# A change to a kernel

A Trainium2 kernel in raw Bass. Each change is traced through the code before it is run; then its result is given, and at the end why.

## The inputs

From the reference program:

~~~python
D_MODEL = 1024
BATCH = 1
SEQ = 512
DEPTH = 2
HEAD_DIM = 64
FOX_HEADS = 8
NSA_HEADS = 8
NSA_KV_HEADS = 2
NSA_GROUP = NSA_HEADS // NSA_KV_HEADS
CMP_BLOCK = 32
CMP_STRIDE = 16
CMP_HIDDEN = 4 * HEAD_DIM
SEL_BLOCK = 64
SEL_TOPK = 16
WINDOW = 512
Q_BLOCK = 128
ROPE_THETA = 500000.0
ROPE_DIM = HEAD_DIM // 4
D_FF = 4 * D_MODEL
RMS_EPS = 1e-6
FORGET_BIAS_INIT = 3.0
FORCE_SCORE = 1e6
NEG_BIG = -1e30
FOX_W = FOX_HEADS * HEAD_DIM
NSA_W = NSA_HEADS * HEAD_DIM
KV_W = NSA_KV_HEADS * HEAD_DIM
SPLITS = (FOX_W, FOX_W, FOX_W, FOX_HEADS, NSA_W, 6 * KV_W, 3 * NSA_HEADS, D_MODEL, D_MODEL)
D_IN = sum(SPLITS)
GRID_W = 64
ROPE_THETA_2 = 10000.0
EPS = 1e-6
PLE_DIM = 256
MLA_HEADS = 8
MLA_Q_LORA = 256
MLA_KV_LORA = 128
MLA_NOPE = 64
MLA_ROPE = 32
MLA_V = 64
GLA_HEADS = 4
GLA_DK = 64
GLA_DV = 128
GLA_GATE_RANK = 16
GLA_GATE_NORM = 16.0
GLA_CHUNK = 64
GQA_HEADS = 16
GQA_KV_HEADS = 4
GQA_HEAD_DIM = 64
N_EXPERTS = 16
EC_CAPACITY_FACTOR = 2
EXPERT_FF = 1024
def setup_inputs(seed=0):
    out = dict(first_inputs(seed))
    for name, value in second_inputs(seed + 1).items():
        if name != "x":
            out[name + "_2"] = value
    return out
def setup_inputs(seed=0):
    import zlib
    import numpy as np
    out = dict(_drawn_inputs(seed))
    spreads = {}
    factors = {'norm_mix': 5.205,
     'b_forget': 3.276,
     'cmp_pos': 8.0,
     'cmp_b1': 8.0,
     'cmp_b2': 6.051,
     'norm_mlp': 3.282,
     'mla_q_norm_2': 8.0,
     'mla_kv_norm_2': 8.0,
     'gla_gate_b_fwd_2': 8.0,
     'gla_gate_w_bwd_2': 3.178,
     'gla_gate_b_bwd_2': 8.0,
     'gla_norm_2': 8.0,
     'gqa_q_norm_2': 8.0,
     'gqa_k_norm_2': 8.0,
     'ple_gate_b_2': 8.0}
    for name, (base, spread) in spreads.items():
        noise = np.random.default_rng([zlib.crc32(name.encode()), seed]).standard_normal(out[name].shape)
        drawn = base * np.exp(spread * noise) if base else spread * noise
        out[name] = __import__('jax').numpy.asarray(drawn.astype(out[name].dtype))
    for name, factor in factors.items():
        out[name] = (out[name] * factor).astype(out[name].dtype)
    return out
~~~

## The kernel

This version passes the check below. Parts that the changes do not touch are left out, as marked.

~~~python
from contextlib import ExitStack, contextmanager
import itertools
import numpy as np
import concourse.bass as bass
from concourse import mybir
F32 = mybir.dt.float32
F32R = mybir.dt.float32r
U32 = mybir.dt.uint32
ALU = mybir.AluOpType
ACT = mybir.ActivationFunctionType
AX = mybir.AxisListType
P = 128
T = 512
TT = T // P
D = 1024
DC = D // P
BANK = 512
NB = 8
RING = 4
# ... lines 20 to 24 left out
DEPTH = 2
# ... lines 26 to 30 left out
D_FF = 4096
# ... lines 32 to 35 left out
NE = 16
CAP = 2 * T // NE
# ... lines 38 to 40 left out
EVEN = dict(cq=0, ckv=256, kpe=384, gq=416, gk=672, gv=928, lr=1440, gr=1472)
SERIAL = itertools.count()
def sbuf(nc, name, shape, dt):
    return nc.sbuf_tensor(f"{name}_{next(SERIAL)}", shape, dt)
# ... lines 45 to 67 left out
def stage(nc, label, names, clear=()):
    with ExitStack() as ctx:
        sems = {n: ctx.enter_context(nc.semaphore(f"{label}_{n}_{next(SERIAL)}")) for n in names.split()}
        with nc.Block() as block:
            yield block, Names(**sems)
        for run in runs_of(list(sems.values()) + list(clear)):
            nc.sync.sem_clear(run)
        nc.all_engine_barrier(sem_only=True)
class Pair:
    def __init__(self, hi, lo):
        self.hi, self.lo = hi, lo
# ... lines 79 to 84 left out
class Ring:
    def __init__(self, nc, ctx):
        self.slots = ctx.enter_context(sbuf(nc, "w_ring", [P, RING, SLOT], F32))
        self.sets = [[ctx.enter_context(nc.semaphore(f"w_ready{a}{s}")) for s in range(RING)] for a in range(2)]
        self.now = 0
    def slot(self, t, kc, n=None):
        return self.slots[:, t % RING, 0:kc * n if n else SLOT].rearrange("p (k n) -> p k n", k=kc)
    def prefetch(self, eng, tiles, n=RING):
# ... lines 93 to 95 left out
def W(dram, kc, c0, n, row0=0):
    return dram[row0:row0 + kc * P, c0:c0 + n].rearrange("(k p) n -> p k n", p=P)
def out(rows, cols, mm, a=None, v=None, behind=0, run=None, bank=None, first=True, final=True, needs=None):
    return Names(rows=rows, cols=cols, mm=mm, a=a, v=v, behind=behind, run=run, bank=bank, first=first, final=final, needs=needs)
def tile(kc, n, load, outs, fence=False, raw=False):
    return Names(kc=kc, n=n, load=load, outs=outs, fence=fence, raw=raw)
def flips(C, src, dst, n=DC, loads=()):
    return Names(C=C, src=src, dst=dst, n=n, loads=list(loads), rms=None)
# ... lines 104 to 106 left out
    rows = norm_rows_of(ring)
    return Names(C=C, src=lambda i, j: rows[:, i, j * P:(j + 1) * P], dst=h, n=DC,
                 loads=[(gain, gain_dram.rearrange("(j p) -> p j", p=P))], rms=Names(gain=gain))
def beside(names, sp, pe, act, dve, pool, sp_after=()):
    return Names(names=names, sp=sp, pe=pe, act=act, dve=dve, pool=pool, sp_after=dict(sp_after))
def gemm(nc, label, ps, ring, tiles, pre=0, nxt=(), lead=None, also=(), side=None, banks=NB):
# ... lines 113 to 116 left out
    with ExitStack() as ctx:
        assert all(t.kc for t in tiles[:n_w])
# ... lines 119 to 131 left out
        bank = [k % banks if o.bank is None else o.bank for k, o in enumerate(outs)]
        before = [max((j for j in range(k) if bank[j] == bank[k] and (outs[j].a or outs[j].v)), default=None) for k in range(len(outs))]
        names = "out_done hi_done split evac_a evac_v chain_a chain_v loaded also flipped lead_hi lead_done"
        with stage(nc, label, f"{names} {side.names}" if side else names, clear=ready) as (block, s):
            s.update(done_a=done_a, done_v=done_v)
            @block.sync
            def _(sp):
                if side:
                    side.sp(sp, s)
                if lead and lead.loads:
                    with nc.allow_non_contiguous_dma("a gain is 4 KB"):
                        for dst, src in lead.loads:
                            sp.dma_start(dst, src).then_inc(s.loaded, 16)
                for n, t in enumerate(tiles[:n_w]):
                    if n < pre:
                        continue
                    if rms and n == 2:
                        sp.wait_ge(s.flipped, DC)
                    if n >= RING:
                        sp.wait_ge(s.split, n - RING + 1)
                        if tiles[n - RING].raw:
                            sp.wait_ge(s.out_done, last[n - RING])
                    for dst, src in t.load(ring.slot(n, t.kc, t.n)):
                        sp.dma_start(dst, src).then_inc(ready[n % RING], 16)
# ... lines 156 to 275 left out
                def _(pool):
                    side.pool(pool, s)
def fm(w, acts, c0, rows, ks, **evac):
    return out(rows, T, [m for j, k in enumerate(ks) for m in products(w[:, j, c0:c0 + rows], acts[:, k, :])], **evac)
def tm(w, acts, i, c0, cols, ks, **evac):
    return out(P, cols, [m for j, k in enumerate(ks) for m in products(acts[:, k, i * P:(i + 1) * P], w[:, j, c0:c0 + cols])], **evac)
def to(dst, eng, scale=1.0, func=ACT.Copy):
# ... lines 283 to 288 left out
        def _(act):
            for src, dst, scale in jobs:
                act.activation(dst.hi, src, ACT.Copy, scale=1.0 if scale is None else scale).then_inc(s.hi_done, 1)
        @block.vector
        def _(dve):
            for n, (src, dst, scale) in enumerate(jobs):
                dve.wait_ge(s.hi_done, n + 1)
                if scale is None:
                    ins = dve.tensor_tensor(dst.lo, src, dst.hi.bitcast(F32), ALU.subtract)
                else:
                    ins = dve.scalar_tensor_tensor(dst.lo, src, scale, dst.hi.bitcast(F32), ALU.mult, ALU.subtract)
                ins.then_inc(s.done, 1)
def flip_into(nc, label, ps, C, jobs):
    with stage(nc, label, "flipped evac_a evac_v") as (block, s):
        @block.tensor
        def _(pe):
            for n, (src, _) in enumerate(jobs):
                if n >= NB:
                    pe.wait_ge(s.evac_v if n % 2 else s.evac_a, (n - NB) // 2 + 1)
                for i in range(TT):
                    mm = pe.transpose(ps[:, n % NB, i * P:(i + 1) * P], src(i), C.ident[:, :])
                mm.then_inc(s.flipped, 1)
        @block.scalar
        def _(act):
            for n, (_, dst) in enumerate(jobs):
                if n % 2 == 0:
                    act.wait_ge(s.flipped, n + 1)
                    act.activation(dst, ps[:, n % NB, :], ACT.Copy).then_inc(s.evac_a, 1)
        @block.vector
        def _(dve):
            for n, (_, dst) in enumerate(jobs):
# ... lines 320 to 383 stand in the diff
def attention(nc, label, ps, C, groups, kind, oT, ring, nxt, cmp=None, scratch=None):
    units = [(g, i) for g in range(len(groups)) for i in range(TT)]
    nu = len(units)
# ... lines 387 to 402 left out
    with ExitStack() as ctx:
        def sb(name, shape):
            return ctx.enter_context(sbuf(nc, f"{label}_{name}", shape, F32))
        sets = 1 if kind == "causal" else 2
# ... lines 407 to 411 left out
        top, total, inv = (sb(n, [P, 8, 2]) for n in ("top", "total", "inv"))
# ... lines 413 to 417 left out
        with stage(nc, label, names) as (block, s):
            def landing(g, i):
                n = keys(i)
                src = ps[:, T_BANK:T_BANK + 2, :].rearrange("p b n -> p (b n)")[:, 0:2 * n]
# ... lines 422 to 428 left out
            def _(sp):
                ring.prefetch(sp, nxt, 2 if cmp else RING)
            @block.tensor
            def _(pe):
                def scores(u):
# ... lines 434 to 437 left out
                    banks = [ps[:, S_BANK + 2 * (u % 2) + a, :] for a in range(2)]
# ... lines 439 to 514 left out
            def _(act):
                def exponentials(u):
# ... lines 517 to 523 left out
                    for a in range(2):
                        act.activation(probs[:, u % (LAG + 1), a, 0:n], ps[:, S_BANK + 2 * (u % 2) + a, 0:n], ACT.Exp,
                                       bias=top[:, u % 8, a:a + 1], accum_out=total[:, u % 8, a:a + 1],
# ... lines 527 to 638 left out
            def _(pe):
                for n, (x, cos, sin) in enumerate(chunks):
                    if n >= NB:
                        pe.wait_ge(s.sined, n - NB + 1)
                    r, w = x.shape
                    pe.matmul(ps[0:r, n % NB, 0:w], perm[0:r, 0:r], x, start=True, stop=True).then_inc(s.swapped, 1)
            @block.gpsimd
            def _(pool):
                for n, (x, cos, sin) in enumerate(chunks):
                    pool.wait_ge(s.swapped, n + 1)
                    r, w = x.shape
                    pool.tensor_tensor(x, x, cos[0:r, 0:w], ALU.mult).then_inc(s.cosined, 1)
# ... lines 651 to 668 left out
    act_chain.link(act.activation(t, t, ACT.Exp, scale=-1.0))
    act.activation(t, t, ACT.Ln, bias=1.0).then_inc(dve_ready, 1)
def load(nc, label, pieces):
    with stage(nc, label, "landed") as (block, s):
        @block.sync
        def _(sp):
            with nc.allow_non_contiguous_dma("small tables"):
                for dst, src in pieces:
                    sp.dma_start(dst, src).then_inc(s.landed, 16)
            sp.wait_ge(s.landed, 16 * len(pieces))
# ... lines 679 to 682 left out
        def sb(name, shape, c=ctx):
            return c.enter_context(sbuf(nc, name, shape, F32))
        w_in = I["w_in"][l]
# ... lines 686 to 763 left out
        half = D_FF // 2
# ... lines 765 to 781 left out
        tiles = up_tiles[0] + down_tiles[0] + up_tiles[1] + down_tiles[1]
        ends = 2 * (ups + downs)
        tail = rms_beside(C, ring, x, lambda c, i: tmp[:, i, :] if c == 0 else norm_rows_of(ring)[:, i, 0:512], ends - downs // 2 - 4, ends - 4)
        gain = ctx.enter_context(sbuf(nc, "n2_tables", [P, DC], F32))
        gemm(nc, "mlp", ps, ring, tiles, 2, nxt, rms_flips(C, I["norm_mlp"][l], h, ring, gain[:, :]), side=tail)
def up_of(I, l, m):
    half = D_FF // 2
# ... lines 789 to 802 left out
    tiles = [tile(4, 512, lambda slot, name=name, c=c: [(slot, W(I[name][l], 4, 512 * c, 512))],
                  lambda w, m=m, c=c, evac=evac: [out(P, T, [q for k in range(4) for q in products(w[:, k, j * P:(j + 1) * P], oT_of[0][:, 4 * m + k, :])],
                                                      **evac(4 * c + j)) for j in range(4)])
             for c in range(2) for m, (name, evac) in enumerate((("w_o_fox", first), ("w_o_nsa", second)))]
    return tiles, mixed_of, oT_of
def residual_tiles(w, actT, chunks, add, row0=0, needs=None, pairwise=False):
    held, quarters = [], chunks // 4
    def piece(w, c, i, q, **more):
        return out(P, 512, [m for j in range(4) for m in products(actT[:, 4 * q + j, i * P:(i + 1) * P], w[:, j, :])],
                   bank=4 * c + i, first=(q == 0), needs=needs(q) if needs and c == 0 and i == 0 else None, **more)
# ... lines 813 to 823 left out
def added(x, alpha=None):
    def add(i, c):
        d = x[:, i, 512 * c:512 * c + 512]
        if alpha is None:
            return dict(v=lambda e, p, st: e.tensor_tensor(d, d, p, ALU.add))
        return dict(v=lambda e, p, st: e.scalar_tensor_tensor(d, d, alpha, p, ALU.mult, ALU.add))
# ... lines 830 to 832 left out
def rms_beside(C, ring, x, junk, front, back):
    rows, st = norm_rows_of(ring), C.norm_st
    SUMS, BIAS, STD = 0, 2, 3
# ... lines 836 to 858 left out
    rows, st = norm_rows_of(ring), C.norm_st
    with stage(nc, "n0", "squared std rstd scaled") as (block, s):
        @block.scalar
        def _(act):
            for i in range(TT):
                act.activation(rows[:, i, :], x[:, i, :], ACT.Square, accum_out=st[:, 0, i:i + 1]).then_inc(s.squared, 1)
                act.wait_ge(s.squared, i + 1)
                act.activation(st[:, 1, i:i + 1], st[:, 0, i:i + 1], ACT.Sqrt, scale=1.0 / D, bias=C.eps[:, :]).then_inc(s.std, 1)
        @block.vector
        def _(dve):
            for i in range(TT):
                dve.wait_ge(s.std, i + 1)
                dve.reciprocal(C.rstd[:, i:i + 1], st[:, 1, i:i + 1]).then_inc(s.rstd, 1)
                dve.wait_ge(s.rstd, i + 1)
                dve.tensor_scalar(rows[:, i, :], x[:, i, :], C.rstd[:, i:i + 1], None, ALU.mult).then_inc(s.scaled, 1)
# ... lines 874 to 884 left out
    rows = ctx.enter_context(sbuf(nc, f"{label}_rows", [P, 2, D], F32))
    stats = ctx.enter_context(sbuf(nc, f"{label}_stats", [P, TT, 2, 6], F32))
    st = ctx.enter_context(sbuf(nc, f"{label}_st", [P, TT, 4], F32))
    def sp(sp, s):
        for n, dram in enumerate((gain_dram, bias_dram)):
# ... lines 890 to 899 left out
    def finish(dve, s, i):
        d = x[:, i, :]
        dve.wait_ge(s.l_moments, i + 1)
        dve.wait_ge(s.l_rows, 32)
        dve.scalar_tensor_tensor(d, d, st[:, i, 0:1], rows[:, 0, :], ALU.subtract, ALU.mult).then_inc(s.l_less, 1)
        dve.wait_ge(s.l_std, i + 1)
        dve.reciprocal(st[:, i, 3:4], st[:, i, 2:3]).then_inc(s.l_less, 1)
        dve.wait_ge(s.l_less, 2 * i + 2)
        dve.scalar_tensor_tensor(d, d, st[:, i, 3:4], rows[:, 1, :], ALU.mult, ALU.add).then_inc(s.l_done, 1)
    def row(i, both=True):
        def go(dve, s):
            moments(dve, s, i)
            finish(dve, s, i)
        return go
# ... lines 914 to 921 left out
    def sb(name, shape):
        return ctx.enter_context(sbuf(nc, name, shape, F32))
# ... lines 924 to 927 left out
    rows = [(t.fb, I["b_forget"][l].rearrange("(h a) -> h a", a=1))]
# ... lines 929 to 966 left out
    fb, pos, w2k, w2v, b1, b2k, b2v = (small[n] for n in ("fb", "pos", "w2k", "w2v", "b1", "b2k", "b2v"))
# ... lines 968 to 971 left out
        for dst, src in ((cos, I["c_cos1"]), (sin, I["c_sin1"])):
            sp.dma_start(dst, src).then_inc(s.r_tables, 16)
    def load_small(sp, s):
        for dst, src in loads:
# ... lines 976 to 1102 left out
    side = beside(names, sp, {8: flip_gates, OUT_CMP: blocks_ready, OUT_GA + 1: flip_hidden, OUT_GA + 2: second_layer, OUT_GA + 4: swap_compressed},
                  {11: forget, 13: open_gates, OUT_CMP + 3: gelu_ready, OUT_GA: rotations_done, OUT_GA + 3: keep_keys, OUT_GB + 4: forget_done},
                  {6: rotate(0), 7: rotate(1), 9: make_blocks, 11: rotate(2), 13: rotate(3), 15: sum_logs, OUT_GA + 1: keep_hidden, OUT_GA + 3: keep_values, OUT_GA + 7: rotate_keys},
                  pool, {3: load_small, 6: swap_pair(0), 7: swap_pair(1), 8: swap_pair(2), 9: swap_pair(3)})
    side.update(kcmp=kcmp, vcmp=vcmp, h_tm=h_tm, blk=blk, b1=b1)
    return side
def sums_norm(nc, label, ps, C, jobs, add, back, ring=None, nxt=()):
# ... lines 1110 to 1116 left out
            def _(sp):
                if nxt:
                    ring.prefetch(sp, nxt)
            @block.scalar
            def _(act):
                for n, (x, _) in enumerate(jobs):
                    if n >= 4:
                        act.wait_ge(s.summed, n - 3)
                    act.activation(sq[:, n % 4, :], x, ACT.Square).then_inc(s.squared, 1)
                act.activation(back_r[:, :, :], back, ACT.Copy).then_inc(s.ones_ready, 1)
                act.wait_ge(s.summed, n_jobs)
                act.activation(r[:, 0, :], ps[0:m, 0, :], ACT.Sqrt, bias=C.eps[0:m, :]).then_inc(s.std, 1)
# ... lines 1129 to 1154 left out
        def sb(name, shape):
            return ctx.enter_context(sbuf(nc, name, shape, F32))
# ... lines 1157 to 1160 left out
            def _(pe):
                for c in range(2):
                    for d in range(2):
                        pe.matmul(ps[:, 2 * c + d, :], gw[:, d, c * P:(c + 1) * P], lr[:, :], start=True, stop=True).then_inc(s.z_done, 1)
            @block.scalar
            def _(act):
                ch = Chain(act, s.chain_a)
                for n in range(4):
                    act.wait_ge(s.z_done, n + 1)
                    ch.link(act.activation(la[:, n, :], ps[:, n, :], ACT.Identity, bias=gb[:, n % 2, n // 2:n // 2 + 1]))
                ch.link(act.activation(t[:, :, :], la[:, :, :], ACT.Abs))
                ch.link(act.activation(t[:, :, :], t[:, :, :], ACT.Exp, scale=-1.0))
                for n in range(4):
                    act.activation(t[:, n, :], t[:, n, :], ACT.Ln, bias=1.0).then_inc(s.log_ready, 1)
# ... lines 1175 to 1193 left out
        def sb(name, shape, dt=F32):
            return ctx.enter_context(sbuf(nc, name, shape, dt))
# ... lines 1196 to 1214 left out
            def _(act):
                act.activation(dec[:, :, :, :], tot[:, :, :, :], ACT.Exp)
                act.wait_ge(s.chain, len(jobs))
                for n, (c, d) in enumerate(jobs):
                    if n >= 2:
                        act.wait_ge(s.mixed, n - 1)
                    act.activation(ex[:, n % 2, 0, :], cum[:, c, d, :], ACT.Exp).then_inc(s.exped, 1)
                    act.activation(ex[:, n % 2, 1, :], cum[:, c, d, :], ACT.Exp, scale=-1.0).then_inc(s.exped, 1)
                    act.activation(ex[:, n % 2, 2, :], ku[:, c, d, :], ACT.Exp).then_inc(s.exped, 1)
        kut = cum[:, :, :, :]
        flip_into(nc, "gf", ps, C, [((lambda i, c=c, d=d: ku[:, c, d, i * P:(i + 1) * P]), kut[:, c, d, :]) for c, d in jobs])
        st = ring.slots[:, :, :].rearrange("p (a b) (n e) -> p a b n e", a=2, n=nch)
# ... lines 1227 to 1232 left out
            def _(sp):
                with nc.allow_non_contiguous_dma("small tables"):
                    sp.dma_start(gn[:, :], I["gla_norm_2"][0].rearrange("(a n) -> a n", a=1).broadcast_to([P, P])).then_inc(s.small_in, 16)
                    for d in range(2):
                        for h in range(4):
                            sp.dma_start(mask[:, d, h % 2, h // 2 * P:(h // 2 + 1) * P], I["c_gmask"][d]).then_inc(s.small_in, 16)
            @block.gpsimd
            def _(pool):
                pool.memset(ring.slots[:, :, :], 0.0).then_inc(s.zeroed, 1)
                pool.memset(att[:, :, :, :], 0.0).then_inc(s.zeroed, 1)
# ... lines 1243 to 1281 left out
            def _(act):
                act.activation(r[:, :, :], r[:, :, :], ACT.Silu).then_inc(s.silu, 1)
                for i in range(TT):
                    act.wait_ge(s.out_done, i + 1)
                    act.activation(sg[:, i, :], ps[:, 4 + i, :], ACT.Square).then_inc(s.squares, 1)
                act.wait_ge(s.reduced, 1)
                act.activation(sm[:, 1, :, :], sm[:, 0, :, :], ACT.Sqrt, scale=1.0 / 128, bias=C.eps[:, :]).then_inc(s.std, 1)
# ... lines 1289 to 1325 left out
def even_tiles(I):
    w_in, E = I["w_in_even_2"][0], EVEN
    return [tile(DC, 256, lambda slot: [(slot, W(w_in, DC, E["cq"], 256))], None),
            tile(DC, 192, lambda slot: [(slot[:, :, 0:160], W(w_in, DC, E["ckv"], 160)), (slot[:, :, 160:192], W(w_in, DC, E["lr"], 32))], None)]
def even_mixer(nc, ps, ring, C, I, x, mixT, og, nxt):
    w_in, w_uq, w_ukv = I["w_in_even_2"][0], I["w_uq_2"][0], I["w_ukv_2"][0]
    E = EVEN
    with ExitStack() as ctx:
        def sb(name, shape, c=ctx):
            return c.enter_context(sbuf(nc, name, shape, F32))
        gains, add, back = sb("mla_g", [P, 3]), sb("add2", [P, 3, 2]), sb("back2", [2, 3, P])
# ... lines 1337 to 1341 left out
        with ExitStack() as c2:
# ... lines 1343 to 1349 left out
            with ExitStack() as c3:
# ... lines 1351 to 1365 left out
                gain, grow = sb("nf_gain", [P, DC], c3), sb("nf_row", [P, D], c3)
# ... lines 1367 to 1371 left out
        with ExitStack() as c2:
# ... lines 1373 to 1386 left out
            with stage(nc, "kp", "copied") as (block, s):
                @block.vector
                def _(dve):
                    for j in range(0, 8, 2):
                        dve.tensor_copy(kh[64:96, j, :], kx[64:96, :])
                @block.scalar
                def _(act):
                    for j in range(1, 8, 2):
                        act.activation(kh[64:96, j, :], kx[64:96, :], ACT.Copy)
# ... lines 1396 to 1401 stand in the diff
        def sb(name, shape, c=ctx):
            return c.enter_context(sbuf(nc, name, shape, F32))
        q, k, v, rq = sb("oq", [P, 8, T]), sb("ok", [P, 4, T]), sb("ov", [P, TT, 256]), sb("orq", [P, TT, 16])
        with ExitStack() as c2:
# ... lines 1406 to 1417 left out
            tiles += [tile(DC, 256, lambda slot, n=n: [(slot, W(w_in, DC, 256 * n, 256))],
                           lambda w, n=n: [fm(w, h, 128 * j, P, range(DC), **side.query(2 * n + j)) for j in range(2)])
                      for n in range(4)]
# ... lines 1421 to 1427 stand in the diff
                        v=lambda a, kb, c=c: v[:, kb, HD * (c // 2):HD * (c // 2) + HD], bias=None, gate=None, cmp=None,
                        sharp=lambda i, c=c: rq[:, i, 2 * c:2 * c + 2]) for c in range(8)]
        attention(nc, "gqa", ps, C, groups, "full", mixT, ring, nxt)
HEAD_BANKS = 4
def heads_beside(nc, ctx, ps, C, I, q, k, rq):
    def sb(name, shape, dt=F32):
        return ctx.enter_context(sbuf(nc, name, shape, dt))
    Q_OUT, V_OUT = 2, 10
    turning = [(q[:, 0:2, :], 0), (q[:, 2:4, :], 1), (k[:, 0:2, :], None), (q[:, 4:6, :], 2), (k[:, 2:4, :], None), (q[:, 6:8, :], 3)]
    before = [sum(x.shape[1] for x, _ in turning[:n]) for n in range(len(turning) + 1)]
# ... lines 1438 to 1461 left out
        for dst, src in tables:
# ... lines 1463 to 1573 left out
    side = beside(names, sp,
                  {3: sum_keys(0), 4: sum_keys(2), 5: flip_keys, 6: then(spread_keys(0), sum_queries(0)), 7: spread_keys(2), 8: sum_queries(1),
                   9: sum_queries(2), V_OUT + 1: sum_queries(3)},
                  {2: square_keys, 4: root_keys, 5: split_hi, 7: root_queries(0), 9: root_queries(1), V_OUT: root_queries(2), V_OUT + 2: root_queries(3)},
                  {2: tables_in, 4: invert_keys, 5: then(split_lo, rotate(0)), 6: scale_keys(0), 7: then(scale_keys(2), rotate(1)),
                   8: then(invert_queries(0), rotate(2)), 9: then(invert_queries(1), rotate(3)), V_OUT: then(invert_queries(2), rotate(4)),
                   V_OUT + 2: rotate(5), V_OUT + 3: invert_queries(3)},
                  pool, {1: load_tables, 5: swaps})
    side.update(query=query)
    return side
ROUTE_A, ROUTE_B = 6, 7
def route_beside(nc, ctx, ps, C, x, xT, pt, pT, pb, I, iota, pos, aff_s, xs, E, i):
    def sb(name, shape):
        return ctx.enter_context(sbuf(nc, f"{name}{i}", shape, F32))
# ... lines 1588 to 1692 left out
    def take_top(lo, hi):
        def go(dve, s):
# ... lines 1695 to 1698 left out
            for n in range(lo, hi):
                src = work[:, (n - 1) % 2, :] if n else affT[:, :]
# ... lines 1701 to 1736 left out
def gather(pe, ps, bank, xs, E, j):
    for t in range(TT):
        for part in (xs.hi, xs.lo):
            mm = pe.matmul(ps[:, bank + j // 4, j % 4 * P:j % 4 * P + P], part[:, t, pairs_of(j)], E.sel_now[:, t, :],
                           start=(t == 0 and part is xs.hi), stop=(t == TT - 1 and part is xs.lo))
# ... lines 1742 to 1753 stand in the diff
            return ctx.enter_context(sbuf(nc, f"{name}{i}", shape, dt))
        back = sb("ex_back", [P, RING - AHEAD, SLOT])
        gate, hid, hidT = sb("gate", [P, 2, 512]), sb("hid", [P, 2, 512]), sb("hidT", [P, DC, P])
# ... lines 1757 to 1762 stand in the diff
        def slot(n):
            n = n % slots
            home, first = (ring.slots, 0) if n < RING else (E.front, RING) if n < RING + AHEAD else (back, RING + AHEAD)
            return home[:, n - first, :].rearrange("p (k n) -> p k n", k=2)
        def in_turns(eng, turn):
            turn(0)
            with eng.Fori(1, turns - 1) as it:
                turn(it)
            turn(turns - 1)
        def first(it):
# ... lines 1773 to 1779 stand in the diff
            @block.sync
            def _(sp):
                def fetch(it, m):
                    w, q, a = order[m // (2 * quarters)], m // 2 % quarters, m % 2
                    src = w[bass.ds(2 * it + a, 1), 256 * q:256 * q + 256, :].rearrange("o (p k) n -> p (o k) n", p=P)
                    sp.dma_start(slot(m), src).then_inc(ready[m % slots], 16)
                def turn(it, tiles):
                    for n in range(tiles):
                        sp.wait_ge(s.tiles_done, tiles_done(it, n))
                        fetch(it + (n + slots) // per, (n + slots) % per)
                for m in range(RING + AHEAD, slots):
                    fetch(0, m)
# ... lines 1792 to 1797 stand in the diff
                    pool.tensor_copy(pos_now[:, :, :], pos[:, :, bass.ds(2 * it, 2)]).then_inc(s.pos_staged, 1)
                def stage_affinities(it):
                    pool.tensor_copy(aff_now.hi[:, :, :], aff_s.hi[:, :, bass.ds(2 * it, 2)]).then_inc(s.aff_staged, 1)
                    pool.tensor_copy(aff_now.lo[:, :, :], aff_s.lo[:, :, bass.ds(2 * it, 2)]).then_inc(s.aff_staged, 1)
# ... lines 1802 to 1810 left out
            def _(pe):
# ... lines 1812 to 1816 left out
                def flip_selection(it):
# ... lines 1818 to 1821 left out
                    mm.then_inc(s.sel_flipped, 1)
                    if not first(it):
                        pe.wait_ge(s.aff_staged, it * 2)
                    for t in range(TT):
                        for part in (aff_now.hi, aff_now.lo):
# ... lines 1827 to 1836 stand in the diff
                        q = m % quarters
                        if m == 0 and not first(it):
                            pe.wait_ge(s.xe_done, it * 2)
                        if m == W2_PAIR:
                            if not last(it):
                                pe.wait_ge(s.selected, it + 1)
# ... lines 1843 to 1857 left out
                        bank = (H1_BANK, H3_BANK, Y_BANK)[m // quarters]
# ... lines 1859 to 1868 left out
                        if m < quarters and not first(it):
# ... lines 1870 to 1872 left out
                            for n in (2 * m, 2 * m + 1):
                                if n >= 2:
                                    pe.wait_ge(s.added, it * SC - SC + n - 1)
                                scatter(n)
                        if m == quarters:
                            flip_selection(it)
# ... lines 1879 to 1888 stand in the diff
                    act.wait_ge(s.gathered, it)
                    for b in range(2):
                        take_rows(act, ps, H1_BANK, E, b).then_inc(s.xe_done, 1)
                def turn(it):
                    act.wait_ge(s.tiles_done, tiles_done(it, 2 * quarters - 1))
# ... lines 1894 to 1898 left out
                    act.wait_ge(s.flipped, it + 1)
                    act.activation(hidT[:, :, :], ps[:, TR_BANK:TR_BANK + 2, :].rearrange("p b (j c) -> p (b j) c", j=4), ACT.Copy).then_inc(s.hidT_done, 1)
                    if not last(it):
                        take(it + 1)
                    act.wait_ge(s.g_done, it + 1)
                    act.wait_ge(s.tiles_done, tiles_done(it, per - 1))
# ... lines 1905 to 1919 stand in the diff
                            add(it * SC - SC + n + 1, n)
                    dve.wait_ge(s.weighed, it + 1)
# ... lines 1922 to 1924 left out
                    ins.then_inc(s.g_done, 1)
# ... lines 1926 to 1928 left out
                    dve.wait_ge(s.tiles_done, tiles_done(it, 4 * quarters - 1))
                    if not first(it):
                        dve.wait_ge(s.flipped, it)
                    dve.tensor_tensor(hid[:, :, :], gate[:, :, :], ps[:, H3_BANK:H3_BANK + 2, :], ALU.mult).then_inc(s.hid_done, 1)
                    dve.wait_ge(s.ye_hi, it + 1)
# ... lines 1934 to 1942 stand in the diff
        o = tm(w, xT[0], t, 0, 256, range(DC), **to(pg[0][:, t, cols], "A", 1.0, ACT.Sigmoid))
        o.mm.append((C.ident[0:4, n:n + 1].broadcast_to([4, P]), pb[0][:, :]))
# ... lines 1945 to 1952 left out
        return out(P, 512, [m for k in range(2) for m in products(pT[0][:, k, t * P:(t + 1) * P], w[:, k, cols])], v=v)
    return ([tile(DC, 256, lambda slot, n=n: [(slot, W(I["ple_gate_w_2"][i], DC, 256 * n, 256))],
# ... lines 1955 to 1961 stand in the diff
        mixT = pair(nc, ctx, f"mixT{i}", [P, DC, T])
        w_o = residual_tiles(I["w_o_2"][i], mixT, DC, added(x, ALPHA), pairwise=True)
        if i % 2:
            odd_mixer(nc, ps, ring, C, I, x, mixT, w_o)
            lead = None
        else:
            og = ctx.enter_context(sbuf(nc, "og", [P, TT, 512], F32))
            even_mixer(nc, ps, ring, C, I, x, mixT, og, w_o)
            lead = flips(C, lambda i, j: og[:, i, j * P:(j + 1) * P], mixT[:, 4:8, :], 4)
        gemm(nc, f"w_o{i}", ps, ring, w_o, RING, ple, lead, side=layer_norm_beside(nc, ctx, C, x, I["ln1_g_2"][i], I["ln1_b_2"][i], f"ln1{i}"))
    with ExitStack() as ctx:
        def sb(name, shape, c=ctx):
            return c.enter_context(sbuf(nc, f"{name}{i}", shape, F32))
        xs = pair(nc, ctx, f"xs{i}", [P, TT, D])
        front, xe, pt = sb("ex_front", [P, AHEAD, SLOT]), sb("xe", [P, 2, DC, CAP]), sb("p", [P, TT, PLE])
        iota, pos, aff_s = sb("iota", [P, CAP]), sb("posd", [P, TT, NE]), pair(nc, ctx, f"affs{i}", [P, TT, NE])
        pos_now, aff_now = sb("pos_now", [P, 2 * TT, 2])[:, 0:TT, :], pair(nc, ctx, f"aff_now{i}", [P, TT, 2])
        sel_now = ctx.enter_context(sbuf(nc, f"sel_now{i}", [P, TT, P], F32R))
        E = Names(front=front, xe=xe, sel_now=sel_now, pos_now=pos_now, aff_now=aff_now,
                  ready=[ctx.enter_context(nc.semaphore(f"ex{i}_ready{n}")) for n in range(RING)], w1=I["w1_2"][i])
        with ExitStack() as c2:
            xT, pT = pair(nc, c2, f"xT{i}", [P, DC, T]), pair(nc, c2, f"pT{i}", [P, 2, T])
            pg, pb = sb("pg", [P, TT, D], c2), sb("pb", [4, 256], c2)
            for n, tensor in (("xT", xT), ("pT", pT), ("pg", pg), ("pb", pb)):
                late[n].append(tensor)
# ... lines 1987 to 1993 stand in the diff
            return ctx.enter_context(sbuf(nc, name, shape, F32))
        ps = ctx.enter_context(nc.psum_tensor("ps", [P, NB, BANK], F32))
        ring = Ring(nc, ctx)
        x = sb("x", [P, TT, D])
        columns = sb("columns", [P, 32])
        C = Names(ident=sb("ident", [P, P]), ones=sb("ones", [P, P]), cmp_row=columns[:, 0:1], eps=columns[:, 1:2], rstd=columns[:, 4:8],
                  norm_st=columns[:, 8:24].rearrange("p (a t) -> p a t", a=4),
                  **{n: ctx.enter_context(sbuf(nc, n, shape, F32R)) for n, shape in
                     (("ident_r", [P, P]), ("tri_neg", [P, P]), ("cmp_neg", [P, TT, 32]))})
# ... lines 2003 to 2006 left out
        with stage(nc, "ct", "copied") as (block, s):
            @block.scalar
            def _(act):
                for dst, src in ((C.ident_r[:, :], C.ident[:, :]), (C.tri_neg[:, :], tri), (C.cmp_neg[:, :, :], cmp)):
                    act.activation(dst, src, ACT.Copy).then_inc(s.copied, 1)
        first_rows(nc, C, x, ring)
# ... lines 2013 to 2020 stand in the diff
    s = np.concatenate([np.sin(ang), np.zeros((len(pos), 1))], 1).astype(np.float32)
    return np.ascontiguousarray(c[:, rows].T), np.ascontiguousarray(s[:, rows].T)
# ... lines 2023 to 2029 left out
def constants():
# ... lines 2031 to 2043 left out
    for n, rot, rows, starts, size in ((2, 32, [16] * 64 + list(range(16)) * 2, (64,), 96), (3, 64, list(range(32)) * 4, (0, 64), P)):
        ax = rot // 2
        base = np.float32(10000.0) ** (-np.arange(0, ax, 2, dtype=np.float32) / np.float32(ax))
        row, col = np.arange(T) // 64, np.arange(T) % 64
# ... lines 2048 to 2067 left out
def kernel(**inputs):
# ... lines 2069 to 2074 left out
    result = nc.dram_tensor("result", (1, T, D), F32, kind="ExternalOutput").ap()
# ... lines 2076 to 2078 left out
~~~

## The check

Each version is built for the chip and then run in the instruction-level simulator with its race detector on. The run must end, and the outputs must be finite and agree with the reference within bounds. A version can fail by a data race, a semaphore race, a deadlock, NaN or inf, wrong values, a read of memory that it has not written, or a refusal by the build. The simulator fills memory that was never written with NaN and refuses most reads of bytes that still belong to an earlier tile.

## Change 1, to the kernel above

~~~diff
--- before.py
+++ after.py
@@ -320,64 +320,6 @@
                 if n % 2:
                     dve.wait_ge(s.flipped, n + 1)
                     dve.tensor_copy(dst, ps[:, n % NB, :]).then_inc(s.evac_v, 1)
-def norm_rows(nc, label, C, x, gain_dram, bias_dram, store=None):
-    with ExitStack() as ctx:
-        rows = ctx.enter_context(sbuf(nc, f"{label}_rows", [P, 2, D], F32))
-        y = ctx.enter_context(sbuf(nc, f"{label}_y", [P, TT, D], F32))
-        st = ctx.enter_context(sbuf(nc, f"{label}_st", [P, 5, TT], F32))
-        SUM, LESS_MEAN, SQUARES, STD, RSTD = range(5)
-        def col(row, i):
-            return st[:, row, i:i + 1]
-        with stage(nc, label, "rows_in summed mean squares std rstd centred done stored") as (block, s):
-            def row(dram):
-                return dram.rearrange("(a n) -> a n", a=1).broadcast_to([P, D])
-            @block.sync
-            def _(sp):
-                sp.dma_start(rows[:, 0, :], row(gain_dram)).then_inc(s.rows_in, 16)
-                if bias_dram is not None:
-                    sp.dma_start(rows[:, 1, :], row(bias_dram)).then_inc(s.rows_in, 16)
-                if store is not None:
-                    for i in range(TT):
-                        sp.wait_ge(s.done, i + 1)
-                        sp.dma_start(store[i * P:(i + 1) * P, :], x[:, i, :]).then_inc(s.stored, 16)
-                    sp.wait_ge(s.stored, 16 * TT)
-            @block.scalar
-            def _(act):
-                def total(i):
-                    act.activation(y[:, i, :], x[:, i, :], ACT.Copy, accum_out=col(SUM, i)).then_inc(s.summed, 1)
-                if bias_dram is not None:
-                    total(0)
-                for i in range(TT):
-                    if bias_dram is not None:
-                        if i + 1 < TT:
-                            total(i + 1)
-                        act.wait_ge(s.mean, i + 1)
-                        act.activation(y[:, i, :], x[:, i, :], ACT.Square, bias=col(LESS_MEAN, i), accum_out=col(SQUARES, i)).then_inc(s.squares, 1)
-                    else:
-                        act.activation(y[:, i, :], x[:, i, :], ACT.Square, accum_out=col(SQUARES, i)).then_inc(s.squares, 1)
-                    act.wait_ge(s.squares, i + 1)
-                    act.activation(col(STD, i), col(SQUARES, i), ACT.Sqrt, scale=1.0 / D, bias=C.eps[:, :]).then_inc(s.std, 1)
-            @block.vector
-            def _(dve):
-                def mean(i):
-                    dve.wait_ge(s.summed, i + 1)
-                    dve.tensor_scalar(col(LESS_MEAN, i), col(SUM, i), -1.0 / D, None, ALU.mult).then_inc(s.mean, 1)
-                if bias_dram is not None:
-                    mean(0)
-                for i in range(TT):
-                    if bias_dram is not None and i + 1 < TT:
-                        mean(i + 1)
-                    dve.wait_ge(s.std, i + 1)
-                    dve.reciprocal(col(RSTD, i), col(STD, i)).then_inc(s.rstd, 1)
-                    if i == 0:
-                        dve.wait_ge(s.rows_in, 16 if bias_dram is None else 32)
-                    dve.wait_ge(s.rstd, i + 1)
-                    if bias_dram is None:
-                        dve.scalar_tensor_tensor(x[:, i, :], x[:, i, :], col(RSTD, i), rows[:, 0, :], ALU.mult, ALU.mult).then_inc(s.done, 1)
-                    else:
-                        dve.scalar_tensor_tensor(y[:, i, :], x[:, i, :], col(LESS_MEAN, i), rows[:, 0, :], ALU.add, ALU.mult).then_inc(s.centred, 1)
-                        dve.wait_ge(s.centred, i + 1)
-                        dve.scalar_tensor_tensor(x[:, i, :], y[:, i, :], col(RSTD, i), rows[:, 1, :], ALU.mult, ALU.add).then_inc(s.done, 1)
 S_BANK, T_BANK, O_BANK = 0, 4, 6
 LAG = 3
 C_SCORES, C_FLIP = 2, LAG + TT - 1
@@ -1396,6 +1338,9 @@
         groups = [Names(chunk=c, qk=lambda a, c=c: (qh[:, 2 * c + a, :], kh[:, 2 * c + a, :]),
                         v=lambda a, kb, c=c: vm[:, kb, HD * (2 * c + a):HD * (2 * c + a) + HD], bias=None, gate=None, cmp=None, sharp=None) for c in range(4)]
         attention(nc, "mla", ps, C, groups, "full", mixT, ring, nxt)
+def odd_tiles(I):
+    w_in = I["w_in_odd_2"][0]
+    return [tile(DC, 256, lambda slot, c=c: [(slot, W(w_in, DC, c, 256))], None) for c in (1024, 0, 256, 512)]
 def odd_mixer(nc, ps, ring, C, I, x, mixT, nxt):
     w_in = I["w_in_odd_2"][0]
     with ExitStack() as ctx:
@@ -1421,7 +1366,7 @@
             tiles.append(tile(DC, 256, lambda slot: [(slot, W(w_in, DC, 1280, 256))],
                               lambda w: [tm(w, h, i, 0, 256, range(DC), **to(v[:, i, :], "AV"[i % 2])) for i in range(TT)]))
             with nc.allow_non_contiguous_dma("narrow columns"):
-                gemm(nc, "oi", ps, ring, tiles, lead=flips(C, lambda i, j: x[:, i, j * P:(j + 1) * P], h), side=side, banks=HEAD_BANKS)
+                gemm(nc, "oi", ps, ring, tiles, RING, lead=flips(C, lambda i, j: x[:, i, j * P:(j + 1) * P], h), side=side, banks=HEAD_BANKS)
         def rows(a):
             return slice(64 * a, 64 * a + 64)
         groups = [Names(chunk=c, qk=lambda a, c=c: (q[rows(a), c, :], k[rows(a), c // 2, :]),
@@ -1742,12 +1687,13 @@
     return mm
 def take_rows(act, ps, bank, E, b):
     return act.activation(E.xe[:, :, 4 * b:4 * b + 4, :], ps[:, bank + b, :].rearrange("p (j a c) -> p a j c", j=4, a=2), ACT.Copy)
-def experts(nc, ps, ring, C, w1, w3, w2, x, xs, iota, pos, aff_s, E, i):
+def experts(nc, ps, ring, C, w1, w3, w2, x, xs, iota, pos, aff_s, E, i, gain, bias, store=None, nxt=()):
     order = (w1, w3, w2)
     quarters = D // 256
     pairs, turns, W2_PAIR = quarters * len(order), NE // 2, 2 * quarters
     per = 2 * pairs
     H1_BANK, H3_BANK, TR_BANK, Y_BANK = 0, 2, 4, 6
+    LAST_BANKS = (4, 5, 0, 1, 2, 3, 4, 5)
     SC = 2 * TT
     with ExitStack() as ctx:
         def sb(name, shape, dt=F32):
@@ -1757,6 +1703,11 @@
         selT_now, g_now = sb("selT_now", [P, T], F32R), sb("g_now", [P, 1])
         xe, sel_now, pos_now, aff_now = (E[n] for n in ("xe", "sel_now", "pos_now", "aff_now"))
         ye = pair(nc, ctx, f"ye{i}", [P, D])
+        rows, y, st = sb("ln2_rows", [P, 2, D]), sb("ln2_y", [P, TT, D]), sb("ln2_st", [P, 5, TT])
+        junk = sb("ln2_junk", [P, TT, D])
+        SUM, LESS_MEAN, SQUARES, STD, RSTD = range(5)
+        def col(row, t):
+            return st[:, row, t:t + 1]
         ready = ring.sets[ring.now] + E.ready
         ring.now ^= 1
         slots = 2 * RING
@@ -1773,7 +1724,7 @@
             return isinstance(it, int) and it == 0
         def last(it):
             return isinstance(it, int) and it == turns - 1
-        names = "tiles_done pos_staged aff_staged selected sel_flipped selT_done weighed g_done gathered xe_done silu hid_done flipped hidT_done ye_hi ye_done scattered added"
+        names = "tiles_done pos_staged aff_staged selected sel_flipped selT_done weighed g_done gathered xe_done silu hid_done flipped hidT_done ye_hi ye_done scattered added n_rows n_sum n_mean n_squares n_std n_rstd n_less n_done stored"
         with stage(nc, f"ex{i}", names, clear=ready) as (block, s):
             def tiles_done(it, n):
                 return it * per + n + 1
@@ -1792,6 +1743,17 @@
                 with sp.Fori(0, turns - 1) as it:
                     turn(it, per)
                 turn(turns - 1, per - slots)
+                for n, dram in enumerate((gain, bias)):
+                    sp.dma_start(rows[:, n, :], dram.rearrange("(a n) -> a n", a=1).broadcast_to([P, D])).then_inc(s.n_rows, 16)
+                for j, t in enumerate(nxt[:RING]):
+                    sp.wait_ge(s.tiles_done, tiles_done(turns - 1, per - slots + j))
+                    for dst, src in t.load(ring.slot(j, t.kc, t.n)):
+                        sp.dma_start(dst, src).then_inc(ring.sets[ring.now][j], 16)
+                if store is not None:
+                    for t in range(TT):
+                        sp.wait_ge(s.n_done, t + 1)
+                        sp.dma_start(store[t * P:(t + 1) * P, :], x[:, t, :]).then_inc(s.stored, 16)
+                    sp.wait_ge(s.stored, 16 * TT)
             @block.gpsimd
             def _(pool):
                 def stage_places(it):
@@ -1827,10 +1789,11 @@
                             mm = pe.matmul(ps[:, TR_BANK + 1, 0:2], sel_now[:, t, :], part[:, t, :],
                                            start=(t == 0 and part is aff_now.hi), stop=(t == TT - 1 and part is aff_now.lo))
                     mm.then_inc(s.weighed, 1)
-                def scatter(n):
+                def scatter(n, bank=None):
                     t, half = n // 2, n % 2
-                    pe.matmul(ps[:, TR_BANK + n % 2, :], selT_now[:, t * P:(t + 1) * P], ye.hi[:, 512 * half:512 * half + 512], start=True, stop=False)
-                    pe.matmul(ps[:, TR_BANK + n % 2, :], selT_now[:, t * P:(t + 1) * P], ye.lo[:, 512 * half:512 * half + 512],
+                    bank = TR_BANK + n % 2 if bank is None else bank
+                    pe.matmul(ps[:, bank, :], selT_now[:, t * P:(t + 1) * P], ye.hi[:, 512 * half:512 * half + 512], start=True, stop=False)
+                    pe.matmul(ps[:, bank, :], selT_now[:, t * P:(t + 1) * P], ye.lo[:, 512 * half:512 * half + 512],
                               start=False, stop=True).then_inc(s.scattered, 1)
                 def turn(it):
                     for m in range(pairs):
@@ -1879,10 +1842,11 @@
                 in_turns(pe, turn)
                 pe.wait_ge(s.ye_done, turns)
                 pe.wait_ge(s.selT_done, turns)
+                pe.wait_ge(s.hid_done, turns)
                 for n in range(SC):
-                    if n >= 2:
-                        pe.wait_ge(s.added, (turns - 1) * SC + n - 1)
-                    scatter(n)
+                    if n >= 6:
+                        pe.wait_ge(s.added, (turns - 1) * SC + n - 5)
+                    scatter(n, LAST_BANKS[n])
             @block.scalar
             def _(act):
                 def take(it):
@@ -1905,15 +1869,26 @@
                     act.activation(ye.hi[:, :], ps[:, Y_BANK:Y_BANK + 2, :].rearrange("p b n -> p (b n)"), ACT.Copy,
                                    scale=g_now[:, :]).then_inc(s.ye_hi, 1)
                 in_turns(act, turn)
+                def total(t):
+                    act.wait_ge(s.added, (turns - 1) * SC + 2 * t + 2)
+                    act.activation(junk[:, t, :], x[:, t, :], ACT.Copy, accum_out=col(SUM, t)).then_inc(s.n_sum, 1)
+                total(0)
+                for t in range(TT):
+                    if t + 1 < TT:
+                        total(t + 1)
+                    act.wait_ge(s.n_mean, t + 1)
+                    act.activation(junk[:, t, :], x[:, t, :], ACT.Square, bias=col(LESS_MEAN, t), accum_out=col(SQUARES, t)).then_inc(s.n_squares, 1)
+                    act.wait_ge(s.n_squares, t + 1)
+                    act.activation(col(STD, t), col(SQUARES, t), ACT.Sqrt, scale=1.0 / D, bias=C.eps[:, :]).then_inc(s.n_std, 1)
             @block.vector
             def _(dve):
                 def select_next(it):
                     dve.wait_ge(s.pos_staged, it)
                     select(dve, E, iota).then_inc(s.selected, 1)
-                def add(count, n):
+                def add(count, n, bank=None):
                     dve.wait_ge(s.scattered, count)
                     d = x[:, n // 2, 512 * (n % 2):512 * (n % 2) + 512]
-                    dve.tensor_tensor(d, d, ps[:, TR_BANK + n % 2, :], ALU.add).then_inc(s.added, 1)
+                    dve.tensor_tensor(d, d, ps[:, TR_BANK + n % 2 if bank is None else bank, :], ALU.add).then_inc(s.added, 1)
                 def turn(it):
                     if not first(it):
                         for n in range(SC):
@@ -1934,9 +1909,31 @@
                     dve.scalar_tensor_tensor(ye.lo[:, :], ps[:, Y_BANK:Y_BANK + 2, :].rearrange("p b n -> p (b n)"), g_now[:, :],
                                              ye.hi[:, :].bitcast(F32), ALU.mult, ALU.subtract).then_inc(s.ye_done, 1)
                 in_turns(dve, turn)
-                for n in range(SC):
-                    dve.wait_ge(s.added, (turns - 2) * SC + n + 1)
-                    add((turns - 1) * SC + n + 1, n)
+                def last_adds(t):
+                    for n in (2 * t, 2 * t + 1):
+                        dve.wait_ge(s.added, (turns - 2) * SC + n + 1)
+                        add((turns - 1) * SC + n + 1, n, LAST_BANKS[n])
+                def mean(t):
+                    dve.wait_ge(s.n_sum, t + 1)
+                    dve.tensor_scalar(col(LESS_MEAN, t), col(SUM, t), -1.0 / D, None, ALU.mult).then_inc(s.n_mean, 1)
+                    dve.wait_ge(s.n_mean, t + 1)
+                def centre(t):
+                    dve.scalar_tensor_tensor(y[:, t, :], x[:, t, :], col(LESS_MEAN, t), rows[:, 0, :], ALU.add, ALU.mult).then_inc(s.n_less, 1)
+                def finish(t):
+                    dve.wait_ge(s.n_std, t + 1)
+                    dve.reciprocal(col(RSTD, t), col(STD, t)).then_inc(s.n_rstd, 1)
+                    dve.wait_ge(s.n_rstd, t + 1)
+                    dve.wait_ge(s.n_less, t + 1)
+                    dve.scalar_tensor_tensor(x[:, t, :], y[:, t, :], col(RSTD, t), rows[:, 1, :], ALU.mult, ALU.add).then_inc(s.n_done, 1)
+                last_adds(0)
+                last_adds(1)
+                dve.wait_ge(s.n_rows, 32)
+                for t in range(TT):
+                    mean(t)
+                    centre(t)
+                    if t + 2 < TT:
+                        last_adds(t + 2)
+                    finish(t)
 def ple_tiles(I, i, xT, pT, pb, C, x, pg):
     def gate(w, n, t):
         cols = slice(256 * n, 256 * n + 256)
@@ -1955,7 +1952,7 @@
                   lambda w, n=n: [gate(w, n, t) for t in range(TT)]) for n in range(4)]
             + [tile(2, D, lambda slot: [(slot, W(I["ple_w_2"][i], 2, 0, D))],
                     lambda w: [embed(w, hf, t) for hf in range(2) for t in range(TT)])])
-def block2_layer(nc, ps, ring, C, x, I, i):
+def block2_layer(nc, ps, ring, C, x, I, i, store, nxt):
     late = {n: [] for n in ("xT", "pT", "pb", "pg")}
     ple = ple_tiles(I, i, late["xT"], late["pT"], late["pb"], C, x, late["pg"])
     with ExitStack() as ctx:
@@ -1987,7 +1984,7 @@
             side = route_beside(nc, c2, ps, C, x, xT, pt, pT, pb, I, iota, pos, aff_s, xs, E, i)
             gemm(nc, f"pl{i}", ps, ring, ple, RING, expert_tiles(I["w1_2"][i]),
                  flips(C, lambda i, j: x[:, i, j * P:(j + 1) * P], xT), side=side, banks=ROUTE_A)
-        experts(nc, ps, ring, C, I["w1_2"][i], I["w3_2"][i], I["w2_2"][i], x, xs, iota, pos, aff_s, E, i)
+        experts(nc, ps, ring, C, I["w1_2"][i], I["w3_2"][i], I["w2_2"][i], x, xs, iota, pos, aff_s, E, i, I["ln2_g_2"][i], I["ln2_b_2"][i], store, nxt)
 def build(nc, I, result, sizes=None):
     with ExitStack() as ctx:
         def sb(name, shape):
@@ -2013,8 +2010,7 @@
         for l in range(DEPTH):
             block1_layer(nc, ps, ring, C, x, I, l, 2 if l else 0, first_tiles(I["w_in"][l + 1]) if l + 1 < DEPTH else even_tiles(I))
         for i in range(DEPTH):
-            block2_layer(nc, ps, ring, C, x, I, i)
-            norm_rows(nc, f"ln2{i}", C, x, I["ln2_g_2"][i], I["ln2_b_2"][i], store=result[0] if i == DEPTH - 1 else None)
+            block2_layer(nc, ps, ring, C, x, I, i, result[0] if i == DEPTH - 1 else None, odd_tiles(I) if i + 1 < DEPTH else ())
 def rope_tables(pos, inv, rows):
     ang = pos.astype(np.float32)[:, None] * inv.astype(np.float32)[None, :]
     c = np.concatenate([np.cos(ang), np.ones((len(pos), 1))], 1).astype(np.float32)
~~~

### Trace

1. The diff, hunk by hunk.
- `norm_rows` is removed: its stage, with `rows`, `y`, `st`.
- `odd_tiles` is new: four tiles at columns 1024, 0, 256, 512 of `w_in_odd_2`.
- `gemm(nc, "oi", ...)` gets `pre = RING`.
- `experts` takes `gain, bias, store, nxt`. It adds `LAST_BANKS`, the buffers `ln2_rows`, `ln2_y`, `ln2_st`, `ln2_junk`, and nine semaphores, `n_rows` to `stored`.
- SP adds the row loads, the prefetch and the stores.
- PE: `scatter` takes a bank. The last eight scatters wait on `hid_done` and reuse banks at distance 6.
- ACT adds `total`, Square and Sqrt after the turns.
- DVE replaces the last adds by `last_adds`, `mean`, `centre`, `finish`.
- `block2_layer` and `build` pass the new arguments.

2. Space. Is there room for 8 + 16 + 16 KiB plus 80 bytes?
- SLOT must hold 8 x 256 floats, 8 KiB, so the ring is 32 KiB; `x` is 16 and the constants are about 3.
- `xs` is 32, `front` plus `back` 32, `xe` 4, `pt` 4, `sel_now` 2, small tables about 1.
- `gate`, `hid`, `hidT` are 12, `selT_now` 2, `ye` 8.
- That is about 148 KiB; with 40 more, about 188. The Trainium skill's SBUF page gives about 208 KiB usable. It fits, with some 20 KiB to spare.

3. PSUM banks of the last scatters. H1 is 0-1, H3 2-3, TR 4-5, Y 6-7. LAST_BANKS is 4,5,0,1,2,3,4,5.
- n=0,1 write 4 and 5. Their last readers are the `hidT` copy and the weight in bank 5. The expert output needs `hidT`, and `ye` is scaled by `g_now`, so `pe.wait_ge(s.ye_done, turns)` is behind both.
- n=2..5 write 0..3. Can H3 still be read? The reader is `dve.tensor_tensor(hid..., gate..., ps[:, H3_BANK...])`, which increments `hid_done` once a turn, 8 in all, and `wait_ge(s.hid_done, turns)` wants 8. H1 feeds `gate`, an input of the same instruction, so its reader is earlier (the wait itself is in lines left out).
- The take of rows from H1 runs only `if not last(it)`, so none is pending in turn 7.
- n=6 rewrites bank 4 after `added >= 56 + 1`, which is add 0. n=7 rewrites bank 5 after 58, add 1. The distance is right: `n - 5` at n=6 is 1.
- DVE reads LAST_BANKS[n] for the same n. Every new write therefore has its bank's reader behind it.

4. Does the count 56 hold? Turns 1 to 7 each make SC = 8 adds of the previous turn, so 56 at the end of `in_turns`. The last eight reach 64. `last_adds(3)` waits for scattered 56 + 7 and 56 + 8; PE makes them after added 57 and 58, from `last_adds(0)`. No circle there. The older wait `(turns - 2) * SC + n + 1` is 49..56, already met, and keeps each column's read-modify-write ordered.

5. Norm loop by hand: can ACT and DVE block each other?
- DVE: adds 0-3, rows wait, mean(0) needs `n_sum` 1. ACT's total(0) needs added 58: met.
- ACT's total(1) needs 60: met before mean(0). ACT then waits `n_mean` 1, Square 0, Sqrt 0.
- DVE centre(0), last_adds(2), giving 62, finish(0) on `n_std` 1. ACT at t=1 runs total(2), needing 62, issued before finish(0).
- DVE mean(1): `n_sum` 2 is there. centre(1), last_adds(3) to 64, finish(1). ACT at t=1 gets `n_mean` 2. At t=2 total(3) needs 64, already made before finish(1) completes.
- t=3: mean(3) needs `n_sum` 4, from ACT's t=2 turn before its Square. ACT makes no total at t=3. The chain ends.

6. Same-engine hazards, since the Vector page says DRAIN does not make a read-after-write safe.
- centre(t) reads `x[:, t]` written by DVE's own adds. Its wait `n_mean >= t+1` follows `n_sum`, which ACT gives only after `added >= 56 + 2t + 2`. Ordered.
- LESS_MEAN: mean waits on its own `n_mean`. RSTD: `n_rstd`. `y`: `n_less >= t+1`.
- `junk[:, t]` is written by total(t) and then Square(t). Square waits `n_mean` t+1, which is behind total(t)'s completion.
- finish(t) overwrites `x[:, t]`, read by total, Square and centre: `n_std` follows Square through `n_squares`, and `n_less` covers centre.
- `accum_out` columns are distinct for each t, and each is read after its semaphore. Every byte read in `st` has a writer.

7. SP. Rows: two DMAs of 16 on `n_rows`, waited at the full 32. Stores wait `n_done` t+1; `stored` is waited only at the full 64. For layer 0 no store exists, and DVE's `n_done` is merely cleared by the stage.

8. Prefetch. per = 24, slots = 8, turn 7. `slot(m)` uses m % 8, so tiles 16..19 sit in ring slots 0..3. The wait for j is `7*24 + 16 + j + 1`, the completion of tile 16 + j, before slot j is overwritten. That agrees with the standing fetch rule (tile n done, then n + 8 fetched). At last-turn end SP has waited only to tile 15, so the new wait is needed, and it is present.

9. Semaphore set. `experts` takes `ring.sets[ring.now]`, flips `now`, and clears the taken set. The prefetch increments the other set, which the `pl` gemm cleared at its own end. The stage's `clear=ready` does not touch it, and `oi` starts from `ring.now`. One DMA per tile gives 16. No wait can be met by foreign increments.

10. Do the four tiles match those of `oi`? The queries load 256*n for n = 0..3, V loads 1280. `Q_OUT = 2` puts two outs before the queries, so one 256-column key tile is first; keys lie between 1024 and 1280. The order is 1024, 0, 256, 512, as `odd_tiles` has it. The key tile's own load is left out. Does anything write ring slots in between? The lead reads `x`, and no printed line of the odd mixer takes ring rows before the gemm. With `n < pre` the first four loads are skipped; n=4 waits `split >= 1`.

11. Engines and operands. The new DVE and ACT instructions are of the forms that `norm_rows` had, in SBUF. PSUM adds have one PSUM input. `x`, `y` and `rows` start in one quadrant. The names `rows`, `y`, `st` and `col` clash with no printed name of `experts`.

12. Weighing. No fault was found. The riskiest new access is the scatter into banks 0..3 while the last turn's readers finish, closed by `pe.wait_ge(s.hid_done, turns)`; next is the ring prefetch, closed by its `tiles_done` wait. What remains is the key tile's unseen load. The forecast is that the version passes.

Verdict before the run: it passes the check (chance of passing: 88 in 100).

### Result

The version deadlocked.

~~~text
DeadlockException: Deadlock detected!
simulate(): machine quiescent with 6 timeline(s) still parked — deadlock:
  The program has branches, so an instruction said to be still to come may never run.
  Core 0: PE is stuck at I-18095 (EventSemaphore, just before kernel.py:1438): oi_n_tables_584 (Sem179) is 0 and must be >= 128. Nothing found on this core adds to it under that name.
  Core 0: DVE is stuck at I-18565 (EventSemaphore, just before kernel.py:1402): oi_n_tables_584 (Sem179) is 0 and must be >= 128. Nothing found on this core adds to it under that name.
  Core 0: ACT is stuck at I-18481 (Activation, kernel.py:1424): oi_n_tables_584 (Sem179) is 0 and must be >= 128. Nothing found on this core adds to it under that name.
  Core 0: PL is stuck at I-18693 (EventSemaphore): barrier_Pool_Activation_PE_DVE_SP_gather (Sem96) is 0 and must be >= 4. SP I-18690 (Drain, just before kernel.py:74) would add 1, but comes 55 instructions after I-17914, where SP is stuck; 39 more instructions would add to it.
  Core 0: SP is stuck at I-17914 (DMACopy, kernel.py:1420): oi_evac_v_576 (Sem187) is 2 and must be >= 4. DVE I-18566 (TensorScalarPtr, kernel.py:1402) would add 1, but comes 1 instruction after I-18565, where DVE is stuck; 9 more instructions would add to it.
~~~

## Trying a fix

PE, DVE and ACT all wait for `oi_n_tables` >= 128, which is eight table DMAs of 16, and it stands at 0. SP is past that point, at a DMA that wants `oi_evac_v` 4 and has 2, held by the stuck DVE. `heads_beside` hangs `load_tables` on tile 1: `{1: load_tables, 5: swaps}`. The change passes `RING` as `pre` to gemm "oi", so `if n < pre: continue` skips tiles 0 to 3, and with them, likely, the call of the `sp_after` entry in a left-out line. The tables are never loaded. The repair must issue them before `swaps`, which waits for work that needs them, for instance from a tile that SP still loads. Key 4 does both and keeps the prefetch. The other printed map, from 3 up, goes with a `pre` of at most 2.

~~~diff
--- before.py
+++ after.py
@@ -1524,5 +1524,5 @@
                    8: then(invert_queries(0), rotate(2)), 9: then(invert_queries(1), rotate(3)), V_OUT: then(invert_queries(2), rotate(4)),
                    V_OUT + 2: rotate(5), V_OUT + 3: invert_queries(3)},
-                  pool, {1: load_tables, 5: swaps})
+                  pool, {4: load_tables, 5: swaps})
     side.update(query=query)
     return side
~~~

Tile 4 is the first that SP loads itself, and it waits only for `split` >= 1. In the failed run SP likely got through tiles 4 and 5 to the swaps without any table, so those waits need no table. Eight DMAs then give 128 before `swaps`. No buffer or count changes. The remaining risks are the unseen key tile and the second layer's expert tail with its stores, which this deadlock hid. A pass is likely. Chance of passing: 90 in 100.

The patched version passed the check.

The run confirms that the missing table loads were the fault, and that tile 4 is reached without them. The patched version was not run on a chip. The patch cures the fault and keeps the prefetch. It gives up the early issue of the tables, which now follow tile 4 and its wait for `split`. The side's `sp`, which runs before the tile loop, is another place for them. The try guessed at the left-out hook call, and marked it likely.

## Why change 1 failed

The rule comes from the code: a hook in a side program's `sp_after` runs only if SP's loop gets past the `continue` for the tile on which the hook is keyed. Before the change, the `oi` call left `pre=0`, so tile 1 was processed and its hook ran.

A chip run (not run) would hang too: the Trainium skill's page on debugging hangs lists an unsatisfiable semaphore wait as a cause.

The trace in hindsight. Step 10 went wrong. It wrote "With `n < pre` the first four loads are skipped; n=4 waits `split >= 1`" and took the loads for all that the `continue` skips. It matched the tile columns but never asked what else hangs on tiles 0 to 3.

Three printed pieces showed it: `sp_after=()` in `beside`, the key `1: load_tables` in `heads_beside`, and `if n < pre:` with its `continue` in `gemm`. The call site of `sp_after` is in left-out lines. Yet the path of a skipped tile through the loop is printed whole, and it holds no hook call, so a hook keyed 1 cannot run from that loop when `pre` is 4.

Step 9 checked the prefetch's ready semaphores, not those of the side program. Step 12 named the key tile's unseen load as what remained, which was not the fault. The deciding steps on the PSUM banks (3), the norm chain (5) and the `tiles_done` counts (8) hold, and the patched version passed with those lines unchanged.

To carry over. When a prefetch count rises so that a load loop skips more tiles, list every hook keyed to the skipped tile numbers, and check that each one's DMAs and semaphore increments are still issued.
